# A change to a kernel

A Trainium2 kernel in Tile. Each change is traced through the code before it is run; then its result is given, and at the end why.

## The inputs

From the reference program:

~~~python
D_MODEL = 1024
BATCH = 1
SEQ = 1024
DEPTH = 2
DEC_BATCH = 8
DEC_SEQ = 1
PAST_LEN = 8192
PAGE_SIZE = 128
N_A_LAYERS = DEPTH // 2
N_B_LAYERS = DEPTH - N_A_LAYERS
A_HEADS = 8
A_DK = D_MODEL // A_HEADS
A_DV = D_MODEL // A_HEADS
A_CHUNK = 64
B_HEAD_DIM = 64
B_HEADS = D_MODEL // B_HEAD_DIM
B_KV_HEADS = 4
B_GROUP = B_HEADS // B_KV_HEADS
WINDOW = 128
BLOCK = 128
ATTN_SCALE = 1.0 / math.sqrt(B_HEAD_DIM)
N_BUCKETS = 32
MAX_DISTANCE = 128
D_FF = 4 * D_MODEL
EPS = 1e-6
NEG = -1e30
kernel_name = 'yoco_hgrn2_swa_sink_decoder'
_drawn_inputs = setup_inputs
def setup_inputs(seed: int = 0) -> dict:
    key = jax.random.key(seed)
    ks = jax.random.split(key, 24)
    f32 = jnp.float32
    d = D_MODEL
    w_buf = min(WINDOW, PAST_LEN)
    def nrm(k, shape, scale):
        return jax.random.normal(k, shape, f32) * scale
    a_in_cols = 2 * A_HEADS * A_DK + 2 * A_HEADS * A_DV
    return {
        'x_prompt': nrm(ks[0], (BATCH, SEQ, d), 1.0),
        'x_sample': nrm(ks[1], (DEC_BATCH, DEC_SEQ, d), 1.0),
        'state_hgrn': nrm(ks[2], (N_A_LAYERS, DEC_BATCH, A_HEADS, A_DK, A_DV), 0.3),
        'cache_k_win': nrm(ks[3], (DEC_BATCH, w_buf, B_KV_HEADS, B_HEAD_DIM), 1.0),
        'cache_v_win': nrm(ks[4], (DEC_BATCH, w_buf, B_KV_HEADS, B_HEAD_DIM), 1.0),
        'w_a_in': nrm(ks[5], (N_A_LAYERS, d, a_in_cols), d ** -0.5),
        'a_lb': nrm(ks[6], (N_A_LAYERS + 1, A_HEADS * A_DK), 0.5),
        'a_gnorm': 1.0 + nrm(ks[7], (N_A_LAYERS, A_DV), 0.02),
        'w_a_out': nrm(ks[8], (N_A_LAYERS, A_HEADS * A_DV, d), (A_HEADS * A_DV) ** -0.5),
        'g_mix': 1.0 + nrm(ks[9], (DEPTH, d), 0.02),
        'g_mlp': 1.0 + nrm(ks[10], (DEPTH, d), 0.02),
        'g_kv': 1.0 + nrm(ks[11], (d,), 0.02),
        'w_kv': nrm(ks[12], (d, 2 * B_KV_HEADS * B_HEAD_DIM), d ** -0.5),
        'w_b_q': nrm(ks[13], (N_B_LAYERS, d, B_HEADS * B_HEAD_DIM), d ** -0.5),
        'b_sink': nrm(ks[14], (N_B_LAYERS, B_HEADS), 0.5),
        'w_b_out': nrm(ks[15], (N_B_LAYERS, B_HEADS * B_HEAD_DIM, d), (B_HEADS * B_HEAD_DIM) ** -0.5),
        'rel_bias': nrm(ks[16], (N_BUCKETS, B_HEADS), 0.5),
        'w_up': nrm(ks[17], (DEPTH, d, D_FF), d ** -0.5),
        'w_down': nrm(ks[18], (DEPTH, D_FF, d), D_FF ** -0.5),
        'g_final': 1.0 + nrm(ks[19], (d,), 0.02),
    }
def setup_inputs(seed=0):
    import zlib
    import numpy as np
    out = dict(_drawn_inputs(seed))
    spreads = {}
    factors = {'a_gnorm': 4.24, 'g_kv': 22.423, 'b_sink': 8.0, 'g_final': 23.147, 'g_mlp': 3.61}
    for name, (base, spread) in spreads.items():
        noise = np.random.default_rng([zlib.crc32(name.encode()), seed]).standard_normal(out[name].shape)
        drawn = base * np.exp(spread * noise) if base else spread * noise
        out[name] = jnp.asarray(drawn.astype(out[name].dtype))
    for name, factor in factors.items():
        out[name] = (out[name] * factor).astype(out[name].dtype)
    return out
~~~

## The kernel

This version passes the check below. Parts that the changes do not touch are left out, as marked.

~~~python
from contextlib import ExitStack
import concourse.bass as bass
import concourse.tile as tile
from concourse import mybir
from concourse._compat import with_exitstack
from concourse.masks import make_identity
F32 = mybir.dt.float32
F32R = mybir.dt.float32r
U32 = mybir.dt.uint32
AF = mybir.ActivationFunctionType
ALU = mybir.AluOpType
PSUM = bass.MemoryType.PSUM
DRAM = bass.MemoryType.DRAM
P = 128
D = 1024
SEQ = 1024
NS = 8
T = SEQ + NS
NK = D // P
NCH = 3
CH = T // NCH
H = 8
HB = 16
KV = 4
DFF = 4096
FG = 4
# ... lines 27 to 32 stand in the diff
@with_exitstack
def trunk(ctx: ExitStack, tc: tile.TileContext, x_prompt, x_sample, state_hgrn, cache_k, cache_v,
          w_a_in, a_lb, a_gnorm, w_a_out, g_mix, g_mlp, g_kv, w_kv, w_b_q, b_sink, w_b_out,
          rel_bias, w_up, w_down, g_final, picks,
          y_prompt, y_sample, st_prompt, st_sample, kc_prompt, vc_prompt, kc_sample, vc_sample):
    nc = tc.nc
    V, S, G, PE, SY = nc.vector, nc.scalar, nc.gpsimd, nc.tensor, nc.sync
    cp = ctx.enter_context(tc.tile_pool(name="const", bufs=1))
    ap = ctx.enter_context(tc.tile_pool(name="act", bufs=NA))
    wp = ctx.enter_context(tc.tile_pool(name="wts", bufs=2))
    pp = ctx.enter_context(tc.tile_pool(name="psum", bufs=8, space=PSUM))
    dp = ctx.enter_context(tc.tile_pool(name="dram", bufs=1, space=DRAM))
    n_tile = [0]
    def uid(name):
        n_tile[0] += 1
        return f"{name}_{n_tile[0]}"
    def A(dt=F32, name="a"):
        return ap.tile([P, T], dt, tag="a", name=uid(name))
    def ps():
        return pp.tile([P, 512], F32, tag="ps", name=uid("ps"))
    CS = [slice(c * CH, (c + 1) * CH) for c in range(NCH)]
    FC = [slice(0, 384), slice(384, 768), slice(768, T)]
    HALF = (slice(0, 512), slice(512, 1024))
    def f32(t):
        return t.bitcast(F32)
    def blk(i):
        return slice(i * P, (i + 1) * P)
    setup = A(F32, "setup")
    rows, rel = setup[:57, :P], setup[:33, P:P + HB + 2 * P + 1]
    rbn = setup[:33, 480:480 + P].rearrange("p (i b h) -> p i b h", i=2, h=HB // 2)
    for r0, src in ((0, g_mix), (16, g_mlp), (32, a_lb)):
        S.dma_start(out=rows[r0:r0 + 16], in_=src.rearrange("l (k p) -> (l k) p", p=P))
    S.dma_start(out=rows[48:56], in_=g_kv.rearrange("(k p) -> k p", p=P))
    S.dma_start(out=rows[56:57], in_=a_gnorm)
    S.dma_start(out=rel[:32, :HB], in_=rel_bias)
    S.dma_start(out=rel[32:33, :HB], in_=b_sink)
    S.dma_start(out=rel[:, HB:], in_=picks)
    xin = {}
    def load_x(i):
        xin[i] = t = A(F32, "xin")
        if i < NBLK:
            SY.dma_start(out=t[:, :D], in_=x_prompt[0, blk(i), :])
        else:
            SY.dma_start(out=t[:NS, :D], in_=x_sample[:, 0, :])
# ... lines 77 to 82 left out
    V.memset(ones_d, 1.0 / D)
    eps_t = cp.tile([P, 1], F32, name="eps_t")
    V.memset(eps_t, EPS)
    o = ps()
    PE.transpose(out=o[:, :57], in_=rows, identity=ident[:57, :57])
    cols = cp.tile([P, 57], F32, name="cols")
    V.tensor_copy(out=cols, in_=o[:, :57])
    gm0, gm1, gl0, gl1, a0, a1, gkv = (cols[:, i * NK:(i + 1) * NK] for i in range(7))
# ... lines 91 to 94 left out
    for i in range(2):
        V.tensor_scalar(out=rbn[:, i], in0=rel[:, i * HG:(i + 1) * HG].unsqueeze(1).broadcast_to([33, NS, HG]),
                        scalar1=-1.0, scalar2=None, op0=ALU.mult)
    V.tensor_scalar(out=rel[:, :HB], in0=rel[:, :HB], scalar1=-1.0, scalar2=None, op0=ALU.mult)
    o = ps()
    for i in range(2):
        PE.matmul(o[:64, i * (P + 1):(i + 1) * (P + 1)], lhsT=rbn[:, i].rearrange("p b h -> p (b h)"),
                  rhs=rel[:, HB:HB + P + 1], start=True, stop=True)
    PE.matmul(o[:, 2 * P + 2:2 * P + 2 + HB], lhsT=rel[:, HB + P + 1:], rhs=rel[:, :HB], start=True, stop=True)
    bias_s = cp.tile([64, 2, P + 1], F32, name="bias_s")
    V.tensor_copy(out=bias_s, in_=o[:64, :2 * P + 2].rearrange("p (i c) -> p i c", i=2))
    nsk = cp.tile([P, HB], F32, name="nsk")
    V.tensor_copy(out=nsk, in_=o[:, 2 * P + 2:2 * P + 2 + HB])
    vrow = cp.tile([HB, 384], F32, name="vrow")
    V.memset(vrow, BIG)
    o = ps()
    PE.matmul(o[:HB, :P], lhsT=rel[:, :HB], rhs=rel[:, HB:HB + P], start=True, stop=True)
    V.tensor_copy(out=vrow[:, P:2 * P], in_=o[:HB, :P])
    scr = dp.tile([HB, P * 384], F32, name="scr")
    scr_t = scr[:, :P * 383].rearrange("h (r c) -> r h c", c=383)
    def toeplitz(g):
# ... lines 116 to 143 stand in the diff
        for i in (1, 0, 2):
            w_in_spec(i * D + h * P)
        if 1 <= h < H - 1:
            w_in_spec(3 * D + (h - 1) * P)
    w_in_spec(3 * D + (H - 2) * P)
# ... lines 149 to 159 stand in the diff
    b_order = ["k0", "v0", 0, 1, 2, 3, "k1", "v1", 4, 5, 6, 7]
    for e in b_order:
        if isinstance(e, str):
            specs.append(dict(src=w_kv, k0=0, nk=NK, c0=(0 if e[0] == "k" else 2 * P) + int(e[1]) * P, ncols=P, g=gkv))
        else:
            specs.append(dict(src=w_b_q[0], k0=0, nk=NK, c0=e * P, ncols=P, g=gm1))
    for k0 in (0, NK // 2):
        for m in range(NK // 2):
            specs.append(dict(src=w_b_out[0], k0=k0, nk=NK // 2, c0=m * 2 * P, ncols=2 * P))
    mlp_specs(1)
    taken, R = [0], None
    def want_raw(n):
        while len(raws) < min(n, len(specs)):
            raws.append(load_raw(**specs[len(raws)]))
# ... lines 174 to 190 stand in the diff
        for step in side[j:]:
            step()
    def job(xs, evac, w=None, col=0, cuts=CS, late=None):
        st = {}
        def step(k, i):
# ... lines 196 to 206 stand in the diff
                    evac(st["o"])
                else:
                    late.append(lambda: evac(st["o"]))
        n = len(xs)
        return [lambda k=k, i=i: step(k, i) for k in range(n) for i in range(3)]
    def split(t):
        h = A(F32R, "h")
        S.activation(out=h, in_=t, func=AF.Copy)
        l = A(F32R, "l")
        V.tensor_tensor(out=l, in0=t, in1=f32(h), op=ALU.subtract)
        return h, l
    def newton(dst, s_ps, r0, tmp):
        V.tensor_tensor(out=tmp, in0=r0, in1=r0, op=ALU.mult)
        V.scalar_tensor_tensor(out=tmp, in0=s_ps, scalar=EPS, in1=tmp, op0=ALU.add, op1=ALU.mult)
        V.tensor_scalar(out=tmp, in0=tmp, scalar1=-0.5, scalar2=1.5, op0=ALU.mult, op1=ALU.add)
        V.tensor_tensor(out=dst, in0=r0, in1=tmp, op=ALU.mult)
    def rstd(dst, parts, n, r0, tmp):
        o = ps()[:, :n]
        for i, t in enumerate(parts):
            PE.matmul(o, lhsT=ones_d, rhs=t, start=(i == 0), stop=(i == len(parts) - 1))
        S.activation(out=r0, in_=o, func=AF.Ln, bias=eps_t)
        S.activation(out=r0, in_=r0, func=AF.Exp, scale=-0.5)
        newton(dst, o, r0, tmp)
    class Stats:
        def __init__(self, eng):
            self.sum, self.last, self.eng = None, None, eng
        def add(self, t, last=False):
            sq = A(F32, "sq")
            S.activation(out=sq, in_=t, func=AF.Square)
            if last:
                self.last = sq
            elif self.sum is None:
                self.sum = sq
            else:
                self.eng.tensor_tensor(out=self.sum, in0=self.sum, in1=sq, op=ALU.add)
        def rstd(self):
            r0, R, tmp = A(F32, "r0"), A(F32, "R"), A(F32, "tmp")
            for cs in CS:
                rstd(R[:, cs], [t[:, cs] for t in (self.sum, self.last) if t is not None], CH, r0[:, cs], tmp[:, cs])
            return R
    want_raw(1)
    for i in range(NBLK // 2, NBLK):
        load_x(i)
    want_raw(2)
    xs = [(A(F32R, "h"), A(F32R, "l")) for _ in range(NK)]
    total, sq0 = A(F32, "total"), []
    for n, part in enumerate((2, 0, 1)):
        want_w(max(0, n - 1))
        for k in range(NK):
            o = ps()
            if part < 2:
                cs = HALF[part]
                for j in range(4):
                    PE.transpose(out=o[:, blk(j)], in_=xin[part * 4 + j][:, blk(k)], identity=ident)
            else:
                cs = slice(SEQ, T)
                PE.transpose(out=o[:, :NS], in_=xin[NBLK][:NS, blk(k)], identity=ident[:NS, :NS])
            o = o[:, :cs.stop - cs.start]
            S.activation(out=xs[k][0][:, cs], in_=o, func=AF.Copy)
# ... lines 266 to 275 left out
    V.tensor_tensor(out=am, in0=a0, in1=a1, op=ALU.max)
    V.tensor_tensor(out=a0, in0=a0, in1=am, op=ALU.subtract)
    V.tensor_tensor(out=a1, in0=a1, in1=am, op=ALU.subtract)
    S.activation(out=a0, in_=a0, func=AF.Exp)
    S.activation(out=a1, in_=a1, func=AF.Exp)
    V.tensor_tensor(out=a1, in0=a0, in1=a1, op=ALU.add)
    V.reciprocal(out=a1, in_=a1)
    lb = cp.tile([P, NK], F32, name="lb")
    V.tensor_tensor(out=lb, in0=a0, in1=a1, op=ALU.mult)
    oml = cp.tile([P, NK], F32, name="oml")
    V.tensor_scalar(out=oml, in0=lb, scalar1=-1.0, scalar2=1.0, op0=ALU.mult, op1=ALU.add)
    stats = Stats(V)
    stats.sum = total
    def opening(dense, late):
        nonlocal R
        mix(dense, [])
        R = stats.rstd()
        for f in late:
            f()
    hctx = ExitStack()
    hp = hctx.enter_context(tc.tile_pool(name="hgrn", bufs=2))
# ... lines 297 to 305 left out
    G.affine_select(out=tri_f, in_=tri_f, pattern=[[1, P]], base=0, channel_multiplier=-1,
                    compare_op=ALU.is_ge, fill=0.0)
# ... lines 308 to 319 left out
    def scaled(name, then):
        def evac(o):
# ... lines 322 to 326 left out
    def head_jobs(h, late=None):
# ... lines 328 to 375 left out
    def head_core(hd):
        h = hd.h
        st = {}
        def turned(src, key, half):
            def f():
                if half == 0:
                    st[key] = A(F32, key)
                o = ps()
                for j in range(4):
                    PE.transpose(out=o[:, blk(j)], in_=getattr(hd, src)[:, blk(half * 4 + j)], identity=ident)
                S.activation(out=st[key][:, HALF[half]], in_=o, func=AF.Copy)
# ... lines 387 to 402 left out
        def inner(half):
            def f():
                o = ps()
                a = o.rearrange("p (j t) -> p j t", t=P)
                for j in range(4):
                    jj = half * 4 + j
                    c0, c1, c2 = jj * P, jj * P + 64, (jj + 1) * P
                    PE.matmul(a[0:64, j, 0:64], lhsT=hd.ka[:, c0:c1], rhs=hd.qa[:, c0:c1], start=True, stop=True)
                    PE.matmul(a[64:128, j, 64:128], lhsT=hd.ka[:, c1:c2], rhs=hd.qa[:, c1:c2], start=True, stop=True)
                    PE.matmul(a[0:64, j, 64:128], lhsT=hd.ko[:, jj, :], rhs=hd.qo[:, jj, :], start=True, stop=True)
                m = attm[half]
                V.copy_predicated(m[0:64], tri[0:64].unsqueeze(1).broadcast_to([64, 4, P]), a[0:64])
                V.copy_predicated(m[64:128, :, 64:128], tri[64:128, 64:128].unsqueeze(1).broadcast_to([64, 4, 64]),
                                  a[64:128, :, 64:128])
            return f
        def states(half):
            def f():
                if half == 0:
                    st["s"] = A(F32, "st")
                    st["fin"] = hp.tile([P, P], F32, tag="sfin", name=uid("sfin"))
                s = st["s"]
                o = ps()
                for j in range(4):
                    jj = half * 4 + j
                    PE.matmul(o[:, blk(j)], lhsT=st["ksT"][:, blk(jj)], rhs=st["vT"][:, blk(jj)], start=True, stop=True)
                for j in range(4):
                    jj = half * 4 + j
                    if jj == 0:
                        V.tensor_copy(out=s[:, blk(1)], in_=o[:, blk(j)])
                    else:
                        V.scalar_tensor_tensor(out=st["fin"] if jj == NBLK - 1 else s[:, blk(jj + 1)], in0=s[:, blk(jj)],
                                               scalar=hd.dec[:, jj:jj + 1], in1=o[:, blk(j)], op0=ALU.mult, op1=ALU.add)
                if half:
                    G.dma_start(out=st_prompt[0, 0, h], in_=st["fin"])
# ... lines 437 to 449 left out
            def f():
                if half == 0:
                    hd.o = A(F32, "o")
                o = ps()
                for j in range(4):
                    jj = half * 4 + j
                    PE.matmul(o[:, blk(j)], lhsT=attm[half][:, j, :], rhs=st["vT"][:, blk(jj)], start=True, stop=(jj == 0))
                    if jj:
                        PE.matmul(o[:, blk(j)], lhsT=hd.qi[:, blk(jj)], rhs=st["s"][:, blk(jj)], start=False, stop=True)
                normed(hd.o[:, HALF[half]], o, P, 4)
# ... lines 460 to 471 left out
    def gate_job(hd):
# ... lines 473 to 476 left out
        return job(xs, scaled("g", got_g))
    def gate_steps(hd):
        def f(half):
            o = ps()
            if half < 2:
                cs = HALF[half]
                for j in range(4):
                    PE.transpose(out=o[:, blk(j)], in_=hd.o[:, blk(half * 4 + j)], identity=ident)
            else:
                cs = slice(SEQ, T)
                PE.transpose(out=o[:, :NS], in_=hd.so, identity=ident[:NS, :NS])
            V.tensor_tensor(out=hd.g[:, cs], in0=o[:, :cs.stop - cs.start], in1=hd.g[:, cs], op=ALU.mult)
        return [lambda i=i: f(i) for i in range(3)]
    heads = []
    for h in range(H):
        late = [] if h == 0 else None
        hd, dense = head_jobs(h, late)
        if h == 0:
            opening(dense[:6 * NK], late)
            dense = dense[6 * NK:]
        side = (gate_steps(heads[h - 2]) if h > 1 else []) + (head_core(heads[h - 1]) if h else [])
        mix(dense, side)
        heads.append(hd)
        if 1 <= h < H - 1:
            mix(gate_job(heads[h - 1]), [])
    og = []
    def split_g(h):
        og.append(split(heads[h].g))
    mix(gate_job(heads[H - 2]) + gate_job(heads[H - 1]),
        head_core(heads[H - 1]) + [lambda h=h: split_g(h) for h in range(4)] + gate_steps(heads[H - 2]))
    for f in gate_steps(heads[H - 1]):
        f()
    for h in range(4, H):
        split_g(h)
    hctx.close()
    def out_proj(ins):
        nonlocal xs, stats
        new, st = [], Stats(G)
        def evac(m):
            def f(o):
                t = A(F32, "y")
                G.tensor_tensor(out=t, in0=f32(xs[m][0]), in1=f32(xs[m][1]), op=ALU.add)
                for c, cs in enumerate(CS):
                    V.tensor_tensor(out=t[:, cs], in0=o[c], in1=t[:, cs], op=ALU.add)
                new.append(split(t))
                st.add(t, last=(m == NK - 1))
            return f
        for m in range(NK):
            mix(job(ins, evac(m)), [])
        xs, stats = new, st
# ... lines 527 to 532 stand in the diff
                for c, cs in enumerate(CS):
                    V.scalar_tensor_tensor(out=r[:, cs], in0=o[c], scalar=0.0, in1=R[:, cs], op0=ALU.max, op1=ALU.mult)
                S.activation(out=r, in_=r, func=AF.Square)
                us.append(split(r))
            return f
        def up_evac_cut(us):
            def f(o):
                r, h, l = A(F32, "r"), A(F32R, "h"), A(F32R, "l")
                for c, cs in enumerate(FC):
                    V.scalar_tensor_tensor(out=r[:, cs], in0=o[c], scalar=0.0, in1=R[:, cs], op0=ALU.max, op1=ALU.mult)
                    S.activation(out=r[:, cs], in_=r[:, cs], func=AF.Square)
                    S.activation(out=h[:, cs], in_=r[:, cs], func=AF.Copy)
# ... lines 545 to 581 stand in the diff
    bctx = ExitStack()
    bp = bctx.enter_context(tc.tile_pool(name="swa", bufs=2))
    def one(shape, name, dt=F32):
        return bp.tile(shape, dt, tag=name, bufs=1, name=name)
    newrows = dp.tile([2, NS, 2 * P], F32, name="newrows")
    qz = [one([P, NS * 64], f"qz{i}") for i in range(2)]
    for t in qz:
        V.memset(t, 0.0)
    def diag(t, h):
        return t[:, h:h + 72 * (NS - 1) + 1:72]
    keys, vals, queries, aTs = {}, {}, {}, {}
    def row_tile():
        return bp.tile([P, P], F32, tag="rows", bufs=3, name=uid("rows"))
    def cache_rows(t, jt, i, dst):
        o = ps()
        PE.transpose(out=o[:, :P], in_=t[:, SEQ - P:SEQ], identity=ident)
        PE.transpose(out=o[:NS, P:2 * P], in_=t[:, SEQ:], identity=ident)
        c, n = row_tile(), row_tile()
        V.tensor_copy(out=c, in_=o[:, :P])
        V.tensor_copy(out=n[:NS], in_=o[:NS, P:2 * P])
        G.dma_start(out=dst[0].rearrange("t h d -> t (h d)")[:, blk(jt)], in_=c)
        G.dma_start(out=newrows[i, :, blk(jt)], in_=n[:NS])
    def k_job(jt, late=None):
        def got_k(kt):
            for e in range(2):
                kh, kl = A(F32R, "KH"), A(F32R, "KL")
                own = slice(e * 64, e * 64 + 64)
                for z in range(2):
                    S.activation(out=kh[z * 64:(z + 1) * 64, :SEQ], in_=kt[own, :SEQ], func=AF.Copy)
                for z in range(2):
                    V.tensor_tensor(out=kl[z * 64:(z + 1) * 64, :SEQ], in0=kt[own, :SEQ], in1=f32(kh[own, :SEQ]),
                                    op=ALU.subtract)
                keys[2 * jt + e] = kh, kl
            cache_rows(kt, jt, 0, kc_prompt)
        return job(xs, scaled("kT", got_k), late=late)
    def v_job(jt, late=None):
        def got_v(vt):
            vh, vl = A(F32R, "VH"), A(F32R, "VL")
            for half in range(2):
                o = ps()
                for j in range(4):
                    PE.transpose(out=o[:, blk(j)], in_=vt[:, blk(half * 4 + j)], identity=ident)
                S.activation(out=vh[:, HALF[half]], in_=o, func=AF.Copy)
                V.tensor_tensor(out=vl[:, HALF[half]], in0=o, in1=f32(vh[:, HALF[half]]), op=ALU.subtract)
            vals[jt] = vh, vl
            cache_rows(vt, jt, 1, vc_prompt)
        return job(xs, scaled("vT", got_v), late=late)
    def q_job(m):
        def evac(o):
            q = A(F32, "q")
            for c, cs in enumerate(CS):
                V.scalar_tensor_tensor(out=q[:, cs], in0=o[c], scalar=-0.125, in1=R[:, cs], op0=ALU.mult, op1=ALU.mult)
            qs = []
            hh = ((m // 2) % 2) * 64
            for e in range(2):
                t = A(F32R, f"qs{e}")
                own, other = slice(e * 64, e * 64 + 64), slice((1 - e) * 64, (1 - e) * 64 + 64)
                S.activation(out=t[own, :SEQ], in_=q[own, :SEQ], func=AF.Copy)
# ... lines 640 to 647 left out
    def scores(B):
        m, i = divmod(B, NBLK)
        qs, bias = queries[m]
        k0 = 0 if i else P
# ... lines 652 to 689 left out
        S.activation(out=ph[:, t0:], in_=ov[:, t0:], func=AF.Copy)
        V.tensor_tensor(out=pl[:, t0:], in0=ov[:, t0:], in1=f32(ph[:, t0:]), op=ALU.subtract)
        phs[B] = ph, pl
    def weighted(B):
# ... lines 694 to 701 left out
        steps = []
        for t in range(0 if i else 1, 2):
            kb = i - 1 + t
            wh, wl = (v[:, kb * P + hh:kb * P + hh + 64] for v in vals[m // 4])
# ... lines 706 to 716 left out
    def window(which, i):
        cache, n, _ = caches[which]
# ... lines 719 to 721 left out
        G.dma_start(out=tb(t)[0:P - 1], in_=cache[bs, 1:P].rearrange("b t h d -> t b (h d)"))
        G.dma_start(out=tb(t)[P - 1:P], in_=newrows[n:n + 1, bs, :])
    def window_out(which, i):
        G.dma_start(out=caches[which][2][4 * i:4 * i + 4].rearrange("b t h d -> t b (h d)"), in_=tb(win[which, i]))
    def sample_steps(jt):
        st = {}
# ... lines 728 to 730 left out
            def f():
                if half == 0:
                    st["kT"] = A(F32, "kwT")
                o = ps()
                for n in range(4):
                    PE.transpose(out=o[:, blk(n)], in_=rows("k", 4 * half + n), identity=ident)
                V.tensor_copy(out=st["kT"][:, HALF[half]], in_=o)
            return f
        def sc():
# ... lines 740 to 745 left out
            nb, nk = bias_s[:, jt, :P], bias_s[:, jt, P:P + 1]
# ... lines 747 to 774 left out
    def ticks(m, extra=()):
        extra, out = list(extra), []
        for B in range(m * NBLK, (m + 1) * NBLK):
# ... lines 778 to 783 left out
            for _ in range(-(-len(extra) // left)):
                out.append(extra.pop(0))
# ... lines 786 to 789 left out
    late = []
    opening(k_job(0, late), late)
    mix(v_job(0) + q_job(0), [])
    for m, es in enumerate(([1], [2], [3, "k1"], ["v1", 4], [5], [6], [7])):
# ... lines 794 to 799 left out
        if m == 5:
            s0, s1 = sample_steps(0), sample_steps(1)
            extra = s0[:2] + s1[:2] + s0[2:] + [lambda i=i: window_out("k", i) for i in range(2)]
        if m == 6:
            extra = [lambda i=i: window_out("v", i) for i in range(2)]
        mix(dense, ticks(m, extra))
    heads_a = [split(aTs[m]) for m in range(4)]
    ys, new = [], []
    st = Stats(G)
    def add_evac(m, last):
        def f(o):
            for c, cs in enumerate(CS):
                V.tensor_tensor(out=ys[m][:, cs], in0=o[c], in1=ys[m][:, cs], op=ALU.add)
            if last:
                new.append(split(ys[m]))
                st.add(ys[m], last=(m == NK - 1))
        return f
    def half_pass(ins, last):
        dense = []
        for m in range(NK):
            def w(m=m, cell=half_w):
                if not last:
                    y = A(F32, "y")
                    G.tensor_tensor(out=y, in0=f32(xs[m][0]), in1=f32(xs[m][1]), op=ALU.add)
                    ys.append(y)
                if m % 2 == 0:
                    cell["w"] = take_w()
                return cell["w"]
            dense += job(ins, add_evac(m, last), w=w, col=(m % 2) * P)
        return dense
    half_w = {}
    first = half_pass(heads_a, False)
    side = ticks(NK - 1, s1[2:])
    for B in range(NK * NBLK, NK * NBLK + LP):
        if B - LT < NK * NBLK:
            side.append(lambda B=B: turn(B - LT))
        side.append(lambda B=B: weighted(B - LP))
    mix(first[:72], side)
    mix(first[72:], [])
    mix(half_pass([split(aTs[m]) for m in range(4, NK)], True), [])
    bctx.close()
    xs, stats = new, st
# ... lines 842 to 853 stand in the diff
            n = cs.stop - cs.start
            blocks = range(cs.start // P, -(-cs.stop // P))
            widths = [P if i < NBLK else NS for i in blocks]
            rc = cp.tile([P, 3, 3], F32, tag="rc", bufs=2, name=uid("rc"))
            def norm():
                o = ps()
                for j, w in enumerate(widths):
                    PE.matmul(o[:w, j:j + 1], lhsT=sq[:, j * P:j * P + w], rhs=ones_d[:, 0:1], start=True, stop=True)
                for p, js in ((P, [j for j, w in enumerate(widths) if w == P]), (NS, [j for j, w in enumerate(widths) if w == NS])):
                    if js:
                        c = slice(js[0], js[-1] + 1)
                        S.activation(out=rc[:p, 0, c], in_=o[:p, c], func=AF.Ln, bias=eps_t[:p])
                        S.activation(out=rc[:p, 0, c], in_=rc[:p, 0, c], func=AF.Exp, scale=-0.5)
                        newton(rc[:p, 2, c], o[:p, c], rc[:p, 0, c], rc[:p, 1, c])
            def out_block(j, i, w, t, half):
                def f():
                    o = ps()
                    for q in range(4):
                        PE.transpose(out=o[:w, blk(q)], in_=ys[half * 4 + q][:, i * P:i * P + w], identity=ident)
                    V.scalar_tensor_tensor(out=t[:w, HALF[half]], in0=o[:w], scalar=rc[:w, 2, j:j + 1],
                                           in1=gfb[:w, HALF[half]], op0=ALU.mult, op1=ALU.mult)
                    if half and i < NBLK:
                        SY.dma_start(out=y_prompt[0, blk(i), :], in_=t[:, :D])
                    elif half:
                        SY.dma_start(out=y_sample[:, 0, :], in_=t[:NS, :D])
                return f
            steps = [norm]
            for j, (i, w) in enumerate(zip(blocks, widths)):
                t = A(F32, "yo")
                steps += [out_block(j, i, w, t, half) for half in range(2)]
            return steps
        side = []
        for cs in FC:
            n = cs.stop - cs.start
            sq = A(F32, "sqc")[:, :n]
            dense = []
            def evac(m, cs=cs, n=n, sq=sq):
                def f(o):
                    y = ys[m][:, cs]
                    V.tensor_tensor(out=y, in0=o[0], in1=y, op=ALU.add)
                    if m == 0:
                        S.activation(out=sq, in_=y, func=AF.Square)
                    else:
                        t = A(F32, "sq")[:, :n]
                        S.activation(out=t, in_=y, func=AF.Square)
                        (V if m == NK - 1 else G).tensor_tensor(out=sq, in0=sq, in1=t, op=ALU.add)
                return f
            for m in range(NK):
                dense += job(us, evac(m), w=lambda m=m: ws[m // 2], col=(m % 2) * P, cuts=[cs])
            mix(dense, side)
            side = [lambda: None] * 3 + close(cs, sq)
        for f in side:
            f()
    mlp(1, final=finish)
_INS = ['x_prompt', 'x_sample', 'state_hgrn', 'cache_k_win', 'cache_v_win', 'w_a_in', 'a_lb', 'a_gnorm', 'w_a_out',
        'g_mix', 'g_mlp', 'g_kv', 'w_kv', 'w_b_q', 'b_sink', 'w_b_out', 'rel_bias', 'w_up', 'w_down', 'g_final']
# ... lines 910 to 920 left out
def kernel(**inputs):
# ... lines 922 to 928 left out
    for name in _INS:
        a = _np.ascontiguousarray(inputs[name])
        arrays[f"in_{name}_dram"] = a
        args.append(nc.dram_tensor(f"in_{name}_dram", a.shape, _mybir.dt.from_np(a.dtype), kind="ExternalInput").ap())
    a = _picks()
    arrays["picks_dram"] = a
    args.append(nc.dram_tensor("picks_dram", a.shape, _mybir.dt.from_np(a.dtype), kind="ExternalInput").ap())
    for i, shape in enumerate(_OUTS):
        args.append(nc.dram_tensor(f"out_{i}_dram", shape, F32, kind="ExternalOutput").ap())
# ... lines 938 to 941 left out
~~~

## The check

Each version is built for the chip and then run in the instruction-level simulator with its race detector on. The run must end, and the outputs must be finite and agree with the reference within bounds. A version can fail by a data race, a semaphore race, a deadlock, NaN or inf, wrong values, a read of memory that it has not written, or a refusal by the build. The simulator fills memory that was never written with NaN and refuses most reads of bytes that still belong to an earlier tile. Tile gives a tile its slot at its first write; tiles of one tag take their slots in the order in which the code first writes them, while other ready work may be reordered; a deadlock over slots is found when the kernel is built. The race detector takes semaphore waits and drains, with what follows from them, as order. Queue order serves between TensorE's matmuls and transposes, except in the row-tile case below; on another engine it does not order a compute instruction's write after an earlier compute instruction's read, whatever the distance. It also counts as data races, when nothing orders them, two engines on one PSUM bank and 32-partition quadrant, reads included; two matmuls from different row tiles of one tiling mode into one bank and quadrant; and two Pool instructions in which different Q7 cores both read or both write the same 16 partitions, the cores being counted from each operand's start partition. A wait on an engine's compute instruction covers its earlier compute instructions. Most reads of SBUF or PSUM bytes last written under another tensor's name are refused, padding included.

## Change 1, to the kernel above

~~~diff
--- before.py
+++ after.py
@@ -27,6 +27,9 @@
 NBLK = SEQ // P
 NG = DFF // (FG * P)
 NA = 36
+NR, NW = 2, 5
+TH = T // 2
+CQ = T // 4
 LT, LP = 2, 3
 EPS = 1e-6
 BIG = 1e30
@@ -116,28 +119,66 @@
         hs = slice(2 * g, 2 * g + 2)
         tc.keep_in_program_order(G.dma_start(out=scr[hs].rearrange("h (r c) -> h r c", c=384),
                                              in_=vrow[hs].unsqueeze(1).broadcast_to([2, P, 384])))
-    def load_raw(src, k0, nk, c0, ncols, **_):
-        raw = wp.tile([P, nk, ncols], F32, tag="wraw", bufs=3, name=uid("wr"))
-        SY.dma_start(out=raw, in_=src[k0 * P:(k0 + nk) * P, c0:c0 + ncols].rearrange("(k p) c -> p k c", p=P))
+    def load_raw(src, k0, nk, c0, ncols, c1=None, **_):
+        raw = wp.tile([P, NK * P], F32, tag="wraw", bufs=NR, name=uid("wr")).rearrange("p (k c) -> p k c", k=nk)
+        rows_of = src[k0 * P:(k0 + nk) * P].rearrange("(k p) c -> p k c", p=P)
+        if c1 is None:
+            SY.dma_start(out=raw, in_=rows_of[:, :, c0:c0 + ncols])
+        else:
+            SY.dma_start(out=raw[:, :, :P], in_=rows_of[:, :, c0:c0 + P])
+            SY.dma_start(out=raw[:, :, P:], in_=rows_of[:, :, c1:c1 + P])
         return raw
+    def unit(nk):
+        t = wp.tile([P, 2, NK * P // 2], F32R, tag="w", bufs=NW, name=uid("w"))
+        return t[:, 0].rearrange("p (k c) -> p k c", k=nk), t[:, 1].rearrange("p (k c) -> p k c", k=nk)
     def split_w(raw, k0, nk, ncols, g=None, uniform=None, **_):
-        hi = wp.tile([P, nk, ncols], F32R, tag="whi", name=uid("wh"))
-        lo = wp.tile([P, nk, ncols], F32R, tag="wlo", name=uid("wl"))
-        if g is not None:
-            for k in range(nk):
-                S.activation(out=hi[:, k], in_=raw[:, k], func=AF.Copy, scale=g[:, k0 + k:k0 + k + 1])
-                V.scalar_tensor_tensor(out=lo[:, k], in0=raw[:, k], scalar=g[:, k0 + k:k0 + k + 1],
-                                       in1=f32(hi[:, k]), op0=ALU.mult, op1=ALU.subtract)
-        elif uniform is not None:
-            S.activation(out=hi, in_=raw, func=AF.Copy, scale=uniform)
-            V.scalar_tensor_tensor(out=lo.rearrange("p k c -> p (k c)"), in0=raw.rearrange("p k c -> p (k c)"),
-                                   scalar=uniform, in1=f32(hi).rearrange("p k c -> p (k c)"),
-                                   op0=ALU.mult, op1=ALU.subtract)
-        else:
-            S.activation(out=hi, in_=raw, func=AF.Copy)
-            V.tensor_tensor(out=lo, in0=raw, in1=f32(hi), op=ALU.subtract)
-        return hi, lo
-    specs, raws, loaded = [], [], []
+        out = []
+        for i in range(2):
+            n = nk // 2
+            hi, lo = unit(n)
+            part = raw[:, i * n:(i + 1) * n]
+            if g is not None:
+                for j in range(n):
+                    k = k0 + i * n + j
+                    S.activation(out=hi[:, j], in_=part[:, j], func=AF.Copy, scale=g[:, k:k + 1])
+                    V.scalar_tensor_tensor(out=lo[:, j], in0=part[:, j], scalar=g[:, k:k + 1],
+                                           in1=f32(hi[:, j]), op0=ALU.mult, op1=ALU.subtract)
+            elif uniform is not None:
+                S.activation(out=hi, in_=part, func=AF.Copy, scale=uniform)
+                V.scalar_tensor_tensor(out=lo.rearrange("p k c -> p (k c)"), in0=part.rearrange("p k c -> p (k c)"),
+                                       scalar=uniform, in1=f32(hi).rearrange("p k c -> p (k c)"),
+                                       op0=ALU.mult, op1=ALU.subtract)
+            else:
+                S.activation(out=hi, in_=part, func=AF.Copy)
+                V.tensor_tensor(out=lo, in0=part, in1=f32(hi), op=ALU.subtract)
+            out += [(hi[:, j], lo[:, j]) for j in range(n)]
+        return out
+    def split_quad(raw):
+        q = {}
+        a11, a12, a21, a22 = raw[:, :2, :P], raw[:, 2:, :P], raw[:, :2, P:], raw[:, 2:, P:]
+        s1 = mlp_pool[0].tile([P, 2, P], F32, tag="s1", bufs=1, name=uid("s1"))
+        def parts(src, names):
+            if len(names) == 2:
+                hi, lo = unit(4)
+            else:
+                t = mlp_pool[0].tile([P, 2, 2, P], F32R, tag="s1w", bufs=2, name=uid("s1w"))
+                hi, lo = t[:, 0], t[:, 1]
+            S.activation(out=hi, in_=src, func=AF.Copy)
+            V.tensor_tensor(out=lo, in0=src, in1=f32(hi), op=ALU.subtract)
+            for i, n in enumerate(names):
+                q[n] = [(hi[:, 2 * i + j], lo[:, 2 * i + j]) for j in range(2)]
+        def tt(out, in0, in1, op):
+            ENG_S.tensor_tensor(out=out, in0=in0, in1=in1, op=op)
+        return q, [lambda: tt(s1, a21, a22, ALU.add),
+                   lambda: parts(raw[:, :, :P], ("a11", "a12")),
+                   lambda: tt(a21, a11, a21, ALU.subtract),
+                   lambda: tt(a11, s1, a11, ALU.subtract),
+                   lambda: tt(a12, a12, a11, ALU.subtract),
+                   lambda: parts(s1, ("s1",)),
+                   lambda: parts(raw[:, :, :P], ("s2", "s4")),
+                   lambda: parts(raw[:, :, P:], ("s3", "a22"))]
+    specs, raws, loaded, mlp_pool, pend = [], [], [], [None], []
+    ENG_S, ENG_T = G, G
     def w_in_spec(c):
         specs.append(dict(src=w_a_in[0], k0=0, nk=NK, c0=c, ncols=P, g=gm0))
     for h in range(H):
@@ -149,11 +190,17 @@
     w_in_spec(3 * D + (H - 1) * P)
     def mlp_specs(layer):
         for g in range(NG):
-            for f in range(FG):
+            for i, f in enumerate(mlp_order(g)):
                 specs.append(dict(src=w_up[layer], k0=0, nk=NK, c0=(g * FG + f) * P, ncols=P, g=gl[layer]))
-            if layer == 0 or g < NG - 1:
-                for m in range(NK // 2):
-                    specs.append(dict(src=w_down[layer], k0=g * FG, nk=FG, c0=m * 2 * P, ncols=2 * P))
+                if i == 0 and g:
+                    for m in range(NK // 2):
+                        specs.append(dict(src=w_down[layer], k0=(g - 1) * FG, nk=FG, c0=m * P,
+                                          c1=m * P + D // 2, ncols=2 * P))
+        if layer == 0:
+            for m in range(NK // 2):
+                specs.append(dict(src=w_down[layer], k0=(NG - 1) * FG, nk=FG, c0=m * 2 * P, ncols=2 * P))
+    def mlp_order(g):
+        return (0, 2, 1, 3) if g < NG - 1 else (0, 1, 2, 3)
     for m in range(NK):
         specs.append(dict(src=w_a_out[0], k0=0, nk=NK, c0=m * P, ncols=P, uniform=gn))
     mlp_specs(0)
@@ -174,17 +221,27 @@
     def want_w(n):
         want_raw(n)
         while len(loaded) < min(n, len(specs)):
-            loaded.append(split_w(raws[len(loaded)], **specs[len(loaded)]))
+            n = len(loaded)
+            if "c1" in specs[n]:
+                q, steps = split_quad(raws[n])
+                loaded.append(q)
+                pend.extend(steps)
+            else:
+                loaded.append(split_w(raws[n], **specs[n]))
     def take_w():
         n = taken[0]
         taken[0] += 1
+        while pend:
+            pend.pop(0)()
         want_w(n + 2)
-        want_raw(n + 3)
+        want_raw(n + NR)
         return loaded[n]
     def mix(dense, side):
         j = 0
         for i, step in enumerate(dense):
             step()
+            if pend:
+                pend.pop(0)()
             while j < len(side) and (j + 1) * len(dense) <= (i + 1) * len(side):
                 side[j]()
                 j += 1
@@ -196,11 +253,11 @@
             if k == 0 and i == 0:
                 st["w"] = w() if w else take_w()
                 st["o"] = [ps()[:, :c.stop - c.start] for c in cuts]
-            hi, lo = st["w"]
+            hi, lo = st["w"][k]
             xh, xl = xs[k]
             ww, xx = ((hi, xh), (lo, xh), (hi, xl))[i]
             for c, cs in enumerate(cuts):
-                PE.matmul(st["o"][c], lhsT=ww[:, k, col:col + P], rhs=xx[:, cs],
+                PE.matmul(st["o"][c], lhsT=ww[:, col:col + P], rhs=xx[:, cs],
                           start=(k == 0 and i == 0), stop=(k == n - 1 and i == 2))
             if k == n - 1 and i == 2:
                 if late is None:
@@ -527,6 +584,8 @@
     def mlp(layer, final=None):
         nonlocal xs, stats
         ys, new, st = [], [], Stats(G)
+        mctx = ExitStack()
+        mp = mlp_pool[0] = mctx.enter_context(tc.tile_pool(name="mlp", bufs=6))
         def up_evac(us):
             def f(o):
                 r = A(F32, "r")
@@ -545,37 +604,105 @@
                     V.tensor_tensor(out=l[:, cs], in0=r[:, cs], in1=f32(h[:, cs]), op=ALU.subtract)
                 us.append((h, l))
             return f
-        def down_evac(g, m):
+        h1, h2 = slice(0, TH), slice(TH, T)
+        def M(name):
+            return mp.tile([P, T], F32R, tag="u", name=uid(name))
+        def two(src, hi, lo):
+            S.activation(out=hi, in_=src, func=AF.Copy)
+            V.tensor_tensor(out=lo, in0=src, in1=f32(hi), op=ALU.subtract)
+        def up_evac_quad(rs, pairs, side):
             def f(o):
-                if g == 0:
-                    y = A(F32, "y")
-                    G.tensor_tensor(out=y, in0=f32(xs[m][0]), in1=f32(xs[m][1]), op=ALU.add)
-                    ys.append(y)
+                r = A(F32, "r")
+                for c, cs in enumerate(CS):
+                    V.scalar_tensor_tensor(out=r[:, cs], in0=o[c], scalar=0.0, in1=R[:, cs], op0=ALU.max, op1=ALU.mult)
+                S.activation(out=r, in_=r, func=AF.Square)
+                rs.append(r)
+                if len(rs) % 2:
+                    b11 = M("b11")
+                    two(r[:, h1], b11[:, h1], b11[:, h2])
+                    pairs.append(dict(b11=(b11[:, h1], b11[:, h2])))
+                    return
+                r1, b = rs[-2], pairs[-1]
+                def tt(out, in0, in1):
+                    ENG_T.tensor_tensor(out=out, in0=in0, in1=in1, op=ALU.subtract)
+                def both(r, at1, at2, tile_of):
+                    h, l = tile_of("h"), tile_of("l")
+                    two(r, h, l)
+                    for n, at in ((at1, h1), (at2, h2)):
+                        if n:
+                            b[n] = (h[:, at], l[:, at])
+                tt(r1[:, h1], r1[:, h2], r1[:, h1])
+                tt(r1[:, h2], r[:, h2], r1[:, h2])
+                both(r, "b21", "b22", lambda n: A(F32R, n))
+                side.append(lambda: tt(r[:, h2], r[:, h2], r1[:, h1]))
+                side.append(lambda: both(r1, "t1", "t3", lambda n: A(F32R, n)))
+                side.append(lambda: tt(r[:, h1], r[:, h1], r[:, h2]))
+                side.append(lambda: both(r, "t4", "t2", M))
+            return f
+        QUAD = (("x", "a11", "b11", 0, 0), ("w", "a12", "b21", 0, 0), ("x", "s2", "t2", 0, 1), ("z", "s1", "t1", 1, 1),
+                ("x", "s3", "t3", 1, 1), ("z", "s4", "b22", 0, 1), ("x", "a22", "t4", 1, 0))
+        def down_quad(m, pairs):
+            bank, st = {}, {}
+            def step(chain, a, b, i, j, c):
+                if not st:
+                    st["w"] = take_w()
+                start = (chain, c) not in bank
+                if start:
+                    bank[chain, c] = ps()[:, :CQ]
+                o = bank[chain, c]
+                cs = slice(c * CQ, (c + 1) * CQ)
+                for k in range(2):
+                    hi, lo = st["w"][a][k]
+                    xh, xl = pairs[k][b]
+                    for n, (ww, xx) in enumerate(((hi, xh), (lo, xh), (hi, xl))):
+                        PE.matmul(o, lhsT=ww, rhs=xx[:, cs], start=(start and k == 0 and n == 0), stop=(k == 1 and n == 2))
+                y = ys[m + i * NK // 2][:, j * TH + c * CQ:j * TH + (c + 1) * CQ]
+                V.tensor_tensor(out=y, in0=o, in1=y, op=ALU.add)
+            return [lambda p=p, c=c: step(*p, c) for p in QUAD for c in range(2)]
+        def down_evac(m):
+            def f(o):
                 y = ys[m]
                 for c, cs in enumerate(CS):
                     V.tensor_tensor(out=y[:, cs], in0=o[c], in1=y[:, cs], op=ALU.add)
-                if g == NG - 1:
-                    new.append(split(y))
-                    st.add(y, last=(m == NK - 1))
+                new.append(split(y))
+                st.add(y, last=(m == NK - 1))
             return f
+        def residual(m):
+            y = A(F32, "y")
+            G.tensor_tensor(out=y, in0=f32(xs[m][0]), in1=f32(xs[m][1]), op=ALU.add)
+            ys.append(y)
+        prev, side = None, []
         for g in range(NG):
-            us = []
-            if g == 0:
-                late = []
-                opening(job(xs, up_evac(us), late=late), late)
-            for f in range(1 if g == 0 else 0, FG):
-                if final and g == NG - 1 and f == FG - 1:
-                    mix(job(xs, up_evac_cut(us), cuts=FC), [])
+            us, rs, pairs = [], [], []
+            for i, f in enumerate(mlp_order(g)):
+                nxt = []
+                evac = up_evac_quad(rs, pairs, nxt) if g < NG - 1 else up_evac(us)
+                if g == 0 and i == 0:
+                    late = []
+                    opening(job(xs, evac, late=late), late)
+                elif final and g == NG - 1 and i == FG - 1:
+                    mix(job(xs, up_evac_cut(us), cuts=FC), side)
                 else:
-                    mix(job(xs, up_evac(us)), [])
+                    if g == 0:
+                        side = side + [lambda m=m: residual(m) for m in ((0, 1, 2), (3, 4, 5), (6, 7))[i - 1]]
+                    mix(job(xs, evac), side)
+                side = nxt
+                if i == 0 and g:
+                    for m in range(NK // 2):
+                        mix(down_quad(m, prev), side)
+                        side = []
+            prev = pairs
             if layer == 0:
                 toeplitz(g)
-            if final and g == NG - 1:
-                return final(us, ys)
-            for m in range(NK):
-                if m % 2 == 0:
-                    w = take_w()
-                mix(job(us, down_evac(g, m), w=lambda: w, col=(m % 2) * P), [])
+        if final:
+            final(us, ys)
+            mctx.close()
+            return
+        for m in range(NK):
+            if m % 2 == 0:
+                w = take_w()
+            mix(job(us, down_evac(m), w=lambda: w, col=(m % 2) * P), [])
+        mctx.close()
         xs, stats = new, st
     out_proj(og)
     mlp(0)
@@ -842,12 +969,12 @@
     def finish(us, ys):
         ws = []
         for s in range(NK // 2):
-            raw = wp.tile([P, FG, 2 * P], F32, tag="wraw", bufs=3, name=uid("wr"))
+            raw = wp.tile([P, NK * P], F32, tag="wraw", bufs=NR, name=uid("wr")).rearrange("p (k c) -> p k c", k=FG)
             SY.dma_start(out=raw, in_=w_down[1][DFF - FG * P:, s * 2 * P:(s + 1) * 2 * P].rearrange("(k p) c -> p k c", p=P))
             hi, lo = (A(F32R, n)[:, :FG * 2 * P].rearrange("p (k c) -> p k c", k=FG) for n in ("wh", "wl"))
             S.activation(out=hi, in_=raw, func=AF.Copy)
             V.tensor_tensor(out=lo, in0=raw, in1=f32(hi), op=ALU.subtract)
-            ws.append((hi, lo))
+            ws.append([(hi[:, k], lo[:, k]) for k in range(FG)])
         gfb = A(F32, "gfb")
         S.dma_start(out=gfb[:, :D], in_=g_final.rearrange("(o d) -> o d", o=1).broadcast_to([P, D]))
         def close(cs, sq):
~~~

### Trace

1. Hunks in order.
- Constants: NR=2, NW=5, TH=516, CQ=258.
- `load_raw`: one `wraw` shape, 2 slots, optional second column block.
- `unit`/`split_w`: tag `w`, 5 slots of 4096 B, two units per weight.
- `split_quad`: new `s1`, `s1w` tiles, two `w` units, Pool arithmetic in place on `raw`; eight deferred steps.
- `mlp_specs`/`mlp_order`: group order (0,2,1,3), `w_down` specs of group g-1 after the first up of g.
- `want_w`, `take_w`, `mix`: the `pend` list.
- `job`: per-k weight pairs.
- `mlp`: pool `mlp`, tag `u`, 6 slots; `up_evac_quad`, `down_quad`, `residual`, a new loop.
- `finish`: `wraw` shape and `ws` as a list.

2. Shapes. `unit(4)` gives [P,4,128], `unit(2)` gives [P,2,256]; both are 512 columns. `job` takes `st["w"][k]`, then `ww[:, col:col+P]`; for ncols=256, col is 0 or 128. `finish` builds a list of FG pairs, matching its four inputs. Consistent.

3. Is the algebra right? Rows k 0,1 against 2,3 and columns c0 against c1 give a11, a12, a21, a22. `tt(a21, a11, a21)` gives s3=a11-a21, `tt(a11, s1, a11)` gives s2=s1-a11, and `tt(a12, a12, a11)` gives s4=a12-s2. The a11/a12 split precedes both overwrites. On the activation side t1=b12-b11, t3=b22-b12, t2=b22-t1, t4=b21-t2. Chain x holds P1, then P1+s2t2, then +s3t3, then +a22t4; chain z holds s1t1, then +s4b22. Output 11 gets P1+a12b21; 12 gets U2+s1t1+s4b22; 22 gets s1t1+U3; 21 gets U3+a22t4. These are the Winograd sums. The order (0,2,1,3) makes pairs (0,2),(1,3), which agrees with the k halves. No value fault.

4. PSUM in `down_quad`: chains x, w, z times c=0,1 make 6 banks out of 8, each 258 of 512 columns. `start` is set once per chain and bank. A vector read of the partial sum is followed by `start=False` matmuls into the same bank. The Trainium skill's PSUM page says `last_mm` has no effect on the bits and that a synchronised mid-group read is allowed; the tile dependencies order read and write. Each bank holds one chain, started once, so no later `start` clears its bits.

5. Spec order against taking. Group 0 takes ups 0,2,1,3. Group 1 takes up 0, then four quads of group 0, then the other ups. The loop has `if i == 0 and g:` in the same place as `mlp_specs`. The layer 0 tail takes four plain downs; layer 1's are loaded in `finish`. They match.

6. `wraw` with 2 slots: `take_w(n)` flushes `pend` before `want_w(n + 2)` allocates raw n+1. Raw n-1, whose slot it needs, was already split or flushed by `take_w(n-1)`. Closed by `while pend: pend.pop(0)()`.

7. `w` with 5 slots: a quad uses units A (a11,a12) and B (s2,s4), plus C (s3,a22); s1 goes to `s1w`. Two adjacent quads need 6. In quad n's 14 steps, the pending steps of n+1 run one per step: A after step 1, B after step 6, C after step 7. C needs A of n, last read in steps 2 and 3, emitted earlier. Up beside quad needs 2+3=5. No cycle here on its own.

8. `u` with 6 slots: what is live? Each pair needs b11 (1 tile, hi and lo halves) and the h,l of `both(r, "t4", "t2", M)` (2 tiles), so two pairs need exactly 6. Every one is read by all four `down_quad(m, prev)`. Question: is a seventh requested before the quads?

9. Run `mix` with a 24-step job and `side` of 4. The test `(j + 1) * 24 <= (i + 1) * 4` fires side[0] after i=5, side[1] after 11, side[2] after 17 and side[3] after 23. `step()` comes before the while loop. The evac runs inside step 23 (`k == n - 1 and i == 2`), so the evac precedes side[3]. side[3] is the `both(r, "t4", "t2", M)` lambda.

10. First writes of tag `u`, layer 0:
- g=0, i=0: b11 of pair 0 (1).
- i=1: no M in the evac; `nxt` gets four steps.
- i=2: `side` is those four plus one residual, length 5. side[3] fires at 4*24<=(i+1)*5, i=19, giving h,l of pair 0 (2,3); side[4] is the residual. The evac gives b11 of pair 1 (4).
- i=3: no M; `nxt` again gets four steps.
- g=1, i=0: `side` has exactly 4 entries. Step 23's evac is `up_evac_quad` since g<7, with a fresh `rs`, so `len(rs) % 2` is 1 and `M("b11")` is written (5). Then side[3] writes h (6) and l (7).

11. Can any of 1 to 6 be released before write 7? Tiles 1 to 4 and 6 have readers in all four quads of group 0, emitted afterwards. Tile 5, the new b11, is read by group 1's quads, later still. Tile 7 is the low part of t4/t2 for pair 1. `down_quad(0, prev)` reads it at `("x", "s2", "t2", 0, 1)`, k=1, n=2.

12. Could reordering of ready work rescue it? Releasing b11 of pair 0 needs quad 3's P1. That needs quad 3's A unit, which follows quad 2's B and C in tag `w`. Quad 0's B and C stay held, as their s2, s3, a22 products sit in or behind the blocked chain. A0, B0, C0, A1, B1 fill the five; C1 takes A0's slot, A2 takes A1's, and B2 then finds nothing free. Quad 3's P1 is never ready. Since tiles of a tag are first written in code order, the new b11 cannot yield to tile 7. The cycle closes: l waits for a slot, the slot waits for the quads, the quads wait for l.

13. Tag `a` at that point: xs 16, R 1, ys 8, pairs 8, pair 1's r and the new r make 35 of 36. It does not bind first.

14. SBUF: wts stays at 28672 B (12288+16384 before, 8192+20480 now). act is 36*4128=148608. mlp is 24768+1024+4096=29888. The sum is 207168 of about 212,800, leaving about 5,600 for const. Printed const tiles (cols, bias_s, nsk, vrow and small ones) take about 3 KiB, with identity and ones about 1 KiB more; the full list is left out, so no refusal for space is established.

15. Weighing: algebra and weight slots hold. The `u` tag needs seven live tiles with six slots at the first up of group 1, on every schedule, because the evac in step 23 runs ahead of the last side step. The build should be expected to find this slot deadlock before anything is simulated; a space refusal is the lesser alternative.

Verdict before the run: it deadlocks (chance of passing: 7 in 100).

### Result

The version deadlocked.

~~~text
DeadlockException: Deadlock detected!
Tile l_753_6583 (needed by I-6585, InstTensorTensor from kernel.py::612) is waiting for a slot of tag 'u' of pool 'mlp' (bufs=6); all of that tag's slots are held by b11_700_6128, b11_726_6357, b11_751_6579, h_721_6314, h_752_6582, l_722_6315.
Tile w_775_6778 (needed by I-6779, InstActivation from kernel.py::166) is waiting for a slot of tag 'w' of pool 'wts' (bufs=5); all of that tag's slots are held by w_746_6512, w_747_6518, w_763_6654, w_765_6665, w_770_6731.
Tile wr_790_6958 (needed by I-6959, InstDMACopy from kernel.py::126) is waiting for a slot of tag 'wraw' of pool 'wts' (bufs=2); all of that tag's slots are held by wr_766_6710, wr_778_6834.
Tile ps_780_6838 (needed by I-6839, InstMatmult from kernel.py::658) is waiting for a slot of tag 'ps' of pool 'psum' (bufs=8); all of that tag's slots are held by ps_756_6590, ps_757_6599, ps_762_6646, ps_764_6657, ps_768_6714, ps_769_6723, ps_774_6770, ps_776_6781.
If the tiles on a line above must be live at the same time, raise bufs= for their tag or give some of them another tag.
  line 1065, in kernel: with _tile.TileContext(nc) as tc:
~~~

## Why change 1 failed

Another version passed the same check. Against the failing version (the hunks that bear on the fault; 6 others are left out):

~~~diff
--- before.py
+++ after.py
@@ -618,11 +622,11 @@
                 S.activation(out=r, in_=r, func=AF.Square)
                 rs.append(r)
                 if len(rs) % 2:
-                    b11 = M("b11")
-                    two(r[:, h1], b11[:, h1], b11[:, h2])
-                    pairs.append(dict(b11=(b11[:, h1], b11[:, h2])))
                     return
-                r1, b = rs[-2], pairs[-1]
+                r1, b11 = rs[-2], M("b11")
+                two(r1[:, h1], b11[:, h1], b11[:, h2])
+                b = dict(b11=(b11[:, h1], b11[:, h2]))
+                pairs.append(b)
                 def tt(out, in0, in1):
                     ENG_T.tensor_tensor(out=out, in0=in0, in1=in1, op=ALU.subtract)
                 def both(r, at1, at2, tile_of):
~~~

Tag `u` has six slots. Each pair writes three `u` tiles: `b11`, plus the `h` and `l` of `both(r, "t4", "t2", M)`. Two pairs therefore fill all six, and `down_quad(m, prev)` reads every one of them through its fourth call.

In the first up of group 1, the 24-step job runs its evac in the last dense step. There `if len(rs) % 2:` writes a new group's `M("b11")`. Only afterwards does `mix` run the last of four side steps, the `both` of pair 1. That is the seventh request: `l_753_6583` waits, while three `b11`, two `h` and one `l` hold the slots.

The quads need that `l` for `"t2"`, and the older tiles are released only after the fourth quad. The `w`, `wraw` and `ps` lines of the message are likely the queue behind this. Quad 0 cannot pass its `s2` product, so the units of later quads back up.

The rule is slot order by first write, together with the message's list of holders.

The repair moves `M("b11")` below the early `return`, to `r1, b11 = rs[-2], M("b11")`. The new group's first `u` tile then comes in its second up, after the four quads. The live peak is six, so this cures the cycle. No printed hunk of the repair changes `bufs=6`.

On a chip. The build stops while the instructions are being ordered, so no program exists and nothing reaches a chip.

The trace in hindsight. Steps 8 to 11 decided it, and the holders in the message match their seven tiles. Step 12's picture of `w` also fits: five held, the next one waiting.

Step 10 is false in one place: "those four plus one residual, length 5" with "i=19". The tuple `((0, 1, 2), (3, 4, 5), (6, 7))[i - 1]` gives three residuals at i=2, so the length is 7. 4*24 <= (i+1)*7 first holds at i=13, and side[4] to side[6] are residuals. The count of seven `u` tiles does not change. Step 1 is also false where it gives `split_quad` "two `w` units": its `parts` calls for (a11,a12), (s2,s4) and (s3,a22) each take one, so there are three, as step 7 counts.

Step 14 rested partly on left-out const lines. The build reached scheduling and reported slots, not space. The values in step 3 and the bank reads in step 4 stay not run in this version.

To carry over. When a job's evac and deferred side steps both write tiles of one tag, list the first writes in emitted order, with the evac before the last side step. Compare the live count with `bufs` at the point where a new group starts while the old group's tiles still have readers.
